# Two-layer transformer trunk: differential attention, convolution branch, gated feed-forward

A Trainium2 kernel in raw Bass, and a series of changes to it. Each change is traced through the code, then its result is given.

The sync engine streams weight units into four `raw` slots. For each unit the scalar engine writes a rounded copy to `w_hi`, the vector engine writes the remainder to `w_lo`, and the tensor engine multiplies both into a set of PSUM banks, usually one of the two alternating `acc` sets. `copy_acc` on the scalar engine moves one half of a set into `acc_lo`, and `sum_acc` on the vector engine adds the halves and frees the set through `acc_summed`. For each of a layer's three norms, squares collect in `square_sum`, `mean_square` reduces them on the tensor engine, `norm_start` adds epsilon, `norm_root` takes the reciprocal root and `norm_rstd` refines it. The sync, scalar, vector and tensor engines each walk the layers with their own `loop`, whose `Count` objects turn trip numbers into semaphore values, and the engines are ordered through semaphores alone.

## The inputs

The reference program's inputs, by name, type and shape:

~~~text
x: float32 [1, 256, 1024]
norm_ffn1_g: float32 [2, 1024]
ffn1_w_gate: float32 [2, 1024, 2816]
ffn1_w_up: float32 [2, 1024, 2816]
ffn1_w_down: float32 [2, 2816, 1024]
norm_mix_g: float32 [2, 1024]
w_in: float32 [2, 1024, 5120]
lambda_q1: float32 [2, 64]
lambda_k1: float32 [2, 64]
lambda_q2: float32 [2, 64]
lambda_k2: float32 [2, 64]
subln_g: float32 [2, 128]
rel_bias: float32 [32, 4]
conv_w: float32 [2, 3, 512]
w_branch_attn: float32 [2, 512, 1024]
w_branch_conv: float32 [2, 512, 1024]
w_out: float32 [2, 1024, 1024]
norm_ffn2_g: float32 [2, 1024]
ffn2_w_gate: float32 [2, 1024, 2816]
ffn2_w_up: float32 [2, 1024, 2816]
ffn2_w_down: float32 [2, 2816, 1024]
final_g: float32 [1024]
~~~

## The kernel

This version passes the check below. Parts that the changes do not touch are left out, as marked.

~~~python
import math
from contextlib import ExitStack, contextmanager
import numpy as np
import concourse.bass as bass
from concourse import mybir
F32 = mybir.dt.float32
F32R = mybir.dt.float32r
ACT = mybir.ActivationFunctionType
ALU = mybir.AluOpType
AX = mybir.AxisListType
P = 128
D_MODEL, SEQ, DEPTH = 1024, 256, 2
HEAD_DIM = 64
V_DIM = 2 * HEAD_DIM
ATTN_W = D_MODEL // 2
N_HEADS = ATTN_W // V_DIM
QK_W = N_HEADS * 2 * HEAD_DIM
CONV_W = D_MODEL // 2
CONV_K = 3
D_FF = (((8 * D_MODEL) // 3 + 255) // 256) * 256
NUM_BUCKETS = 32
MAX_EXACT = NUM_BUCKETS // 2
MAX_DISTANCE = 128
NORM_EPS = 1e-6
SUBLN_EPS = 1e-5
MASKED = -1.0e30
KT = D_MODEL // P
FT = D_FF // P
QT = SEQ // P
PAIR = 2
COLS = PAIR * P
UK = 4
RING = 4
LEAD = 3
ACCS = 2
IN_COLS = 2 * QK_W + ATTN_W + 3 * CONV_W + 2 * D_MODEL
GU_ITERS = FT // PAIR
DOWN_UNITS = -(-FT // UK)
DOWN_ITERS = KT // PAIR // 2
QKV_ITERS = (2 * QK_W + ATTN_W) // (2 * COLS)
CONV_T = CONV_W // P
HEAD_ITERS = N_HEADS
GATE_ITERS = IN_COLS // (2 * COLS) - QKV_ITERS - HEAD_ITERS
BRANCH_ITERS = KT // PAIR // 2
OUT_ITERS = KT // PAIR // 2
GU_UNITS, QKV_UNITS = 4, 4
DOWN_BODY = 2 * DOWN_UNITS
UNITS_LAYER = (2 * (GU_ITERS * GU_UNITS + DOWN_ITERS * DOWN_BODY)
               + 4 * (QKV_ITERS + HEAD_ITERS + GATE_ITERS + BRANCH_ITERS + OUT_ITERS))
SETS_LAYER = 2 * 2 * (GU_ITERS + DOWN_ITERS) + 2 * (QKV_ITERS + HEAD_ITERS + GATE_ITERS) \
    + 4 * BRANCH_ITERS + 2 * OUT_ITERS
COPIES_LAYER = SETS_LAYER - 4 * BRANCH_ITERS - 2 * OUT_ITERS
XPAIRS = KT // PAIR
NORMS_LAYER = 3
HEAD_STEPS = 6
STEPS_LAYER = 46
BIAS_ZERO = SEQ - 1
BIAS_LEN = SEQ + P
P_MIX, P_FFN2, P_NEXT, P_CONV, P_SUBLN, P_LAM = 0, KT, 2 * KT, 3 * KT, 3 * KT + CONV_K * CONV_T, \
    3 * KT + CONV_K * CONV_T + 1
PARS = P_LAM + 1
def lambda_init(layer):
    return 0.8 - 0.6 * math.exp(-0.3 * layer)
def bucket_places():
    n = np.arange(SEQ, dtype=np.int32)
    nf = np.maximum(n, MAX_EXACT).astype(np.float32)
    large = MAX_EXACT + (np.log(nf / np.float32(MAX_EXACT)) / np.float32(math.log(MAX_DISTANCE / MAX_EXACT))
                         * np.float32(NUM_BUCKETS - MAX_EXACT)).astype(np.int32)
    bucket = np.where(n < MAX_EXACT, n, np.minimum(large, NUM_BUCKETS - 1))
    places = np.zeros((NUM_BUCKETS, BIAS_LEN), np.float32)
    places[bucket, BIAS_ZERO - n] = 1.0
    return places
def at(t):
    return slice(t, t + PAIR) if isinstance(t, int) else bass.ds(t, PAIR)
class Count:
    def __init__(self, start=0):
        self.fixed, self.moving = start, 0
    def add(self, n=1):
        self.fixed += n
        return self.now
    @property
    def now(self):
        return self.moving + self.fixed
@contextmanager
def loop(eng, n, per, first=0):
    with eng.Fori(first, n) as i:
        before = {c: (c.fixed - first * step, c.moving) for c, step in per.items()}
        for c, step in per.items():
            c.fixed, c.moving = c.fixed - first * step, c.moving + i * step
        yield i
        for c, step in per.items():
            fixed, moving = before[c]
            assert c.fixed - fixed == step, (c.fixed - fixed, step)
            c.fixed, c.moving = fixed + n * step, moving
def wait(eng, *pairs):
    for _, value in pairs:
        if not isinstance(value, int):
            eng.compute_val(value)
    for sem, value in pairs:
        eng.wait_ge(sem, value)
def trunk(nc, x, norm_ffn1_g, ffn1_w_gate, ffn1_w_up, ffn1_w_down, norm_mix_g, w_in,
# ... lines 102 to 104 left out
    with ExitStack() as ctx:
        def sb(name, shape, dt=F32):
            return ctx.enter_context(nc.sbuf_tensor(name, [P, *shape], dt))
        def psum(name, shape):
            return ctx.enter_context(nc.psum_tensor(name, [P, *shape], F32))
        def sem(name):
            return ctx.enter_context(nc.semaphore(name))
# ... lines 112 to 125 left out
        y_tok = gates[:, KT:2 * KT, :].rearrange("p k n -> p (k n)").rearrange("p (t d) -> p t d", t=QT)
        bias = sb("bias", [N_HEADS, SEQ + P])
        acc_lo = [sb(f"acc_lo{s}", [PAIR, SEQ]) for s in range(ACCS)]
        sums = [sb(f"sum{s}", [PAIR, SEQ]) for s in range(ACCS)]
        ffn_store = sb("ffn_store", [2 * PAIR, SEQ])
        silu, hid = ffn_store[:, 0:PAIR, :], ffn_store[:, PAIR:, :]
        part = sb("part", [2 * PAIR, SEQ])
        square = sb("square", [PAIR, SEQ])
        square_sum = sb("square_sum", [PAIR, SEQ])
        mean_sq = sb("mean_sq", [SEQ])
        newton = sb("newton", [SEQ])
        inv = sb("inv", [SEQ])
        rstd = sb("rstd", [SEQ])
        half_rstd = sb("half_rstd", [SEQ])
        out_ms, out_inv, out_rstd = (sb(n, [QT]) for n in ("out_ms", "out_inv", "out_rstd"))
        KEYS = SEQ + P
        head_qkv = sb("head_qkv", [3, SEQ])
        logits, expo = (v[:, :, :].rearrange("p k n -> p (k n)")[:, 0:2 * KEYS].rearrange(
            "p (s k) -> p s k", s=2) for v in (ffn_store, part))
# ... lines 145 to 154 left out
        attn_ms = sb("attn_ms", [N_HEADS * QT])
        attn_inv = sb("attn_inv", [N_HEADS * QT])
        attn_rstd = sb("attn_rstd", [N_HEADS * QT])
        ident = sb("ident", [P])
        mean_ones = sb("mean_ones", [P])
        pars = sb("pars", [DEPTH, PARS])
        cur = sb("cur", [PARS])
        first_g = sb("first_g", [KT])
        eps = sb("eps", [1])
        table_probe = sb("table_probe", [4])
        lam_rows = sb("lam_rows", [4, DEPTH * HEAD_DIM])
        lam_prod = sb("lam_prod", [2, DEPTH * HEAD_DIM])
        lam_scratch = sb("lam_scratch", [2, DEPTH * HEAD_DIM])
        lam_sum = sb("lam_sum", [2 * DEPTH])
        lam_exp = sb("lam_exp", [2, DEPTH])
        lam_diff = sb("lam_diff", [DEPTH])
        table = sb("table", [N_HEADS])
        onehot = part[:, 0:PAIR, :].rearrange("p k n -> p (k n)")[:, 0:BIAS_LEN]
        table_hi = hm[:, 0, :].rearrange("p (h m) -> p h m", h=N_HEADS)
# ... lines 174 to 177 left out
        bias_dram = nc.dram_tensor("bias_scratch", (N_HEADS, P * BIAS_LEN), F32, kind="Internal").ap()
# ... lines 179 to 194 left out
        hi_split = sem("hi_split")
        lo_split = sem("lo_split")
        used = sem("used")
        acc_copied = sem("acc_copied")
        acc_summed = sem("acc_summed")
        gate_ready, silu_done, hid_ready, hid_hi, hid_lo = (sem(n) for n in (
            "gate_ready", "silu_done", "hid_ready", "hid_hi", "hid_lo"))
        x_new, squared, square_added, xg_ready, xm_hi, xm_lo = (sem(n) for n in (
            "x_new", "squared", "square_added", "xg_ready", "xm_hi", "xm_lo"))
        msq_summed, msq_ready, inv_ready = (sem(n) for n in ("msq_summed", "msq_ready", "inv_ready"))
        scored, max_ready, exp_done, prob_ready, prob_turned, prob_copied = (sem(n) for n in (
            "scored", "max_ready", "exp_done", "prob_ready", "prob_turned", "prob_copied"))
        proj_ready, head_copied = sem("proj_ready"), sem("head_copied")
        v_turned, v_copied, pv_done, pv_read = (sem(n) for n in ("v_turned", "v_copied", "pv_done", "pv_read"))
        attn_squared, attn_rstd_ready = sem("attn_squared"), sem("attn_rstd_ready")
        conv_in_ready, conv_started = sem("conv_in_ready"), sem("conv_started")
        out_rstd_ready, pars_ready, onehot_ready = (sem(n) for n in ("out_rstd_ready", "pars_ready", "onehot_ready"))
        attn_ms_ready, attn_inv_ready, attn_scaled, attn_turned, attn_gained, attn_hi = (sem(n) for n in (
            "attn_ms_ready", "attn_inv_ready", "attn_scaled", "attn_turned", "attn_gained", "attn_hi"))
# ... lines 214 to 224 left out
        def wide(v):
            return v.unsqueeze(1).to_broadcast([P, PAIR, SEQ])
        def columns(v):
            return v.rearrange("(k p) -> p k", p=P)
        def y_at(b, t):
            return y_tok[:, t, b * COLS:(b + 1) * COLS].rearrange("p (k d) -> p k d", k=PAIR)
        def turned_at(b, t):
            return side[b].rearrange("p (k t d) -> p k t d", k=PAIR, t=QT)[:, :, t]
        block = ctx.enter_context(nc.Block())
        @block.sync
        def _(sp):
            split = Count(1)
            slot = [0]
            def load(src):
                s = slot[0] % RING
                sp.lower_ap_dma(src)
                wait(sp, (lo_split, split.now))
                sp.dma_start(raw[:, s, 0:src.shape[1], :], src).then_inc(loaded[s], 16)
                split.add()
                slot[0] += 1
            def rows(w, l):
                return w[bass.ds(l, 1)].rearrange("o (k p) n -> p (o k) n", p=P)
            def full(w, l, col):
                for k in range(0, KT, UK):
                    load(rows(w, l)[:, k:k + UK, bass.ds(col, COLS)])
            def two_sets(l, wa, a, wb, b, in_turn=False):
                if not in_turn:
                    full(wa, l, a)
                    full(wb, l, b)
                    return
                for k in range(0, KT, UK):
                    load(rows(wa, l)[:, k:k + UK, bass.ds(a, COLS)])
                    load(rows(wb, l)[:, k:k + UK, bass.ds(b, COLS)])
            def down(w, l, col):
                for k in range(0, FT, UK):
                    load(rows(w, l)[:, k:min(k + UK, FT), bass.ds(col, COLS)])
            for b in range(2):
                half = slice(b * D_MODEL // 2, (b + 1) * D_MODEL // 2)
                sp.dma_start(x_tok[:, :, half],
                             x[0].rearrange("(t p) d -> p t d", p=P)[:, :, half]).then_inc(x_loaded[b], 16)
            with loop(sp, DEPTH, {split: UNITS_LAYER}) as l:
                two_sets(l, ffn1_w_gate, 0, ffn1_w_up, 0, in_turn=True)
                with loop(sp, GU_ITERS, {split: GU_UNITS}, 1) as i:
                    two_sets(l, ffn1_w_gate, i * COLS, ffn1_w_up, i * COLS)
                with loop(sp, DOWN_ITERS, {split: DOWN_BODY}) as i:
                    for j in range(2):
                        down(ffn1_w_down, l, i * (2 * COLS) + j * COLS)
                two_sets(l, w_in, 0, w_in, COLS, in_turn=True)
                with loop(sp, IN_COLS // (2 * COLS), {split: 4}, 1) as i:
                    two_sets(l, w_in, i * (2 * COLS), w_in, i * (2 * COLS) + COLS)
# ... lines 275 to 286 left out
            for n in range(LEAD):
                wait(sp, (lo_split, split.now + n))
                sp.sem_inc(loaded[n], 16)
            for b in (0, 2, 1, 3):
                sp.wait_ge(y_copied[b // 2], b % 2 + 1)
                sp.dma_start(out[0].rearrange("(t p) d -> p t d", p=P)[:, :, b * COLS:(b + 1) * COLS],
                             y_tok[:, :, b * COLS:(b + 1) * COLS]).then_inc(out_stored, 16)
            sp.wait_ge(out_stored, 16 * XPAIRS)
        @block.gpsimd
        def _(pool):
# ... lines 297 to 311 left out
            def par(l, at, src):
                pool.dma_start(pars[:, l, at:at + src.shape[1]], src,
                               allow_slow_non_contiguous=True).then_inc(pars_loaded, 16)
# ... lines 315 to 341 left out
        def _(act):
# ... lines 343 to 356 left out
            def hi(tiles=UK):
                s = slot[0] % RING
                wait(act, (loaded[s], loads.now + 16), (used, split.now + 1))
                nc.scalar.copy(w_hi[:, s, 0:tiles, :], raw[:, s, 0:tiles, :]).then_inc(hi_split, 1)
                split.add()
                slot[0] += 1
                if slot[0] % RING == 0:
                    loads.add(16)
            def copy_acc(units):
                s = sets.fixed % ACCS
                units_done.add(units)
                wait(act, (used, units_done.now), (acc_summed, sets.now + 1))
                nc.scalar.copy(acc_lo[s][:, :, :], acc[s][:, :, SEQ:2 * SEQ]).then_inc(acc_copied, 1)
                sets.add()
            def moving_x(t, moving):
                pair.add()
                wait(act, (x_new, pair.now))
                if moving:
                    act.reg_mov(spare, 0)
                nc.scalar.activation(square[:, :, :], xt[:, at(t), :], ACT.Square).then_inc(squared, 1)
                wait(act, (xg_ready, pair.now))
                if moving:
                    act.reg_mov(spare, 0)
                nc.scalar.copy(xm[:, at(t), 0:SEQ], xg[:, at(t), :]).then_inc(xm_hi, 1)
            def norm_root():
                norm.add()
                wait(act, (msq_ready, norm.now))
                nc.scalar.activation(inv[:, :], mean_sq[:, :], ACT.Abs_reciprocal_sqrt).then_inc(inv_ready, 1)
            def have_table(function):
                nc.scalar.activation(table_probe[:, probes.now:probes.now + 1], eps[:, :], function)
                probes.add()
            def two_sets(between=None):
                hi()
                hi()
                if between:
                    hi()
                    between()
                copy_acc(3 if between else 2)
                hi()
                if not between:
                    hi()
                copy_acc(1 if between else 2)
            def ffn():
                def gate_up(i, first):
                    hi()
                    hi()
                    if first:
                        hi()
                        norm_root()
                    copy_acc(3 if first else 2)
                    hi()
                    hidden.add()
                    wait(act, (gate_ready, hidden.now))
                    nc.scalar.activation(silu[:, :, :], sums[0][:, :, :], ACT.Silu).then_inc(silu_done, 1)
                    if not first:
                        hi()
                    copy_acc(1 if first else 2)
                    wait(act, (hid_ready, hidden.now))
                    if not first:
                        act.reg_mov(spare, 0)
                    nc.scalar.copy(hm[:, at(i * PAIR), 0:SEQ], hid[:, :, :]).then_inc(hid_hi, 1)
                gate_up(0, True)
                with loop(act, GU_ITERS, {split: 4, loads: 16, sets: 2, units_done: 4, hidden: 1}, 1) as i:
                    gate_up(i, False)
                with loop(act, DOWN_ITERS, {split: 12, loads: 48, sets: 2, units_done: 12, pair: 2}) as i:
                    for j in range(2):
                        for k in range(DOWN_UNITS):
                            u = k + LEAD
                            hi(FT - UK * (DOWN_UNITS - 1) if u == DOWN_UNITS - 1 else UK)
                        copy_acc(DOWN_UNITS)
                        moving_x(i * (2 * PAIR) + j * PAIR, True)
# ... lines 428 to 452 left out
            for h in range(N_HEADS):
                last = nc.scalar.copy(bias_rows[:, h, :], side[h][:, 0:BIAS_LEN])
            last.then_inc(bias_copied, 1)
            act.wait_ge(lam_multiplied, 1)
            for s in range(2):
                for l in range(DEPTH):
                    n = s * DEPTH + l
                    last = nc.scalar.activation(lam_scratch[:, s, l * HEAD_DIM:(l + 1) * HEAD_DIM],
                                                lam_prod[:, s, l * HEAD_DIM:(l + 1) * HEAD_DIM], ACT.Copy,
                                                accum_out=lam_sum[:, n:n + 1])
            last.then_inc(lam_summed, 1)
            act.wait_ge(lam_summed, 1)
            nc.scalar.activation(lam_exp[:, :, :], lam_sum[:, :].rearrange("p (s l) -> p s l", s=2),
                                 ACT.Exp).then_inc(lam_exped, 1)
            have_table(ACT.Silu)
            with loop(act, DEPTH, {split: UNITS_LAYER, loads: 4 * UNITS_LAYER, sets: SETS_LAYER,
                                   units_done: UNITS_LAYER, pair: 3 * XPAIRS, norm: NORMS_LAYER,
                                   hidden: 2 * GU_ITERS, head: N_HEADS, projs: 2 * QKV_ITERS, layers: 1,
                                   branch_pairs: XPAIRS}):
                ffn()
                two_sets(norm_root)
                with loop(act, QKV_ITERS, {split: 4, loads: 16, sets: 2, units_done: 4}, 1):
                    two_sets()
                projs.add(2 * QKV_ITERS)
                have_table(ACT.Exp)
                wait(act, (proj_ready, projs.now))
                nc.scalar.copy(head_qkv[:, :, :], proj[:, 0:3 * N_HEADS, :].rearrange(
                    "p (a h) n -> p h a n", a=3)[:, 0]).then_inc(head_copied, 1)
                with loop(act, HEAD_ITERS, {split: 4, loads: 16, sets: 2, units_done: 4, head: 1}) as h:
                    head.add()
                    hi()
                    hi()
                    wait(act, (v_turned, head.now))
                    nc.scalar.copy(v_tok[:, :, :].rearrange("p t d -> p (t d)"), v_ps).then_inc(v_copied, 1)
                    wait(act, (max_ready, head.now))
                    for t, (a, b) in enumerate(((SEQ, KEYS), (0, SEQ))):
                        for s in range(2):
# ... lines 490 to 496 left out
                    copy_acc(2)
                    wait(act, (prob_turned, head.now))
                    nc.scalar.copy(prob_t[:, :], prob_t_ps).then_inc(prob_copied, 1)
                    nc.scalar.copy(head_qkv[:, :, :], proj[:, 1:3 * N_HEADS + 1, :].rearrange(
# ... lines 501 to 588 left out
        def _(dve):
# ... lines 590 to 601 left out
            def own(ins):
                ins.then_inc(vec_step, 1)
                step.add()
                wait(dve, (vec_step, step.now))
            def lo(tiles=UK):
                s = slot[0] % RING
                wait(dve, (hi_split, split.now + 1))
                nc.vector.tensor_tensor(w_lo[:, s, 0:tiles, :], raw[:, s, 0:tiles, :], w_hi[:, s, 0:tiles, :],
                                        ALU.subtract).then_inc(lo_split, 1)
                split.add()
                slot[0] += 1
            def sum_acc():
                s = sets.fixed % ACCS
                sets.add()
                copies.add()
                wait(dve, (acc_copied, copies.now))
                nc.vector.tensor_tensor(sums[s][:, :, :], acc[s][:, :, 0:SEQ], acc_lo[s][:, :, :],
                                        ALU.add).then_inc(acc_summed, 1)
                wait(dve, (acc_summed, sets.now + ACCS))
                return sums[s][:, :, :]
            def take(out, banks, by, op, last_unit):
                sets.add()
                wait(dve, (used, last_unit))
                nc.vector.tensor_tensor(out, banks[:, :, 0:SEQ], by, op).then_inc(acc_summed, 1)
            def taken():
                wait(dve, (acc_summed, sets.now + ACCS))
            def moving_x(t, gains):
                pair.add()
                x_at, g_at, m_at = (v[:, at(t), :] for v in (xt, xg, xm))
                gain = gains.unsqueeze(2).to_broadcast([P, PAIR, SEQ])
                for ap in (x_at, g_at, gain, m_at[:, :, 0:SEQ], m_at[:, :, SEQ:2 * SEQ]):
                    dve.lower_ap(ap)
                wait(dve, (x_new, pair.now))
                nc.vector.tensor_tensor(g_at, x_at, gain, ALU.mult).then_inc(xg_ready, 1)
                wait(dve, (squared, pair.now))
                nc.vector.tensor_tensor(square_sum[:, :, :], square_sum[:, :, :], square[:, :, :],
                                        ALU.add).then_inc(square_added, 1)
                wait(dve, (xm_hi, pair.now))
                nc.vector.tensor_tensor(m_at[:, :, SEQ:2 * SEQ], g_at, m_at[:, :, 0:SEQ],
                                        ALU.subtract).then_inc(xm_lo, 1)
            def norm_start():
                norm.add()
                wait(dve, (msq_summed, norm.now))
                nc.vector.memset(square_sum[:, :, :], 0.0)
                nc.vector.tensor_scalar(mean_sq[:, :], msq_ps, NORM_EPS, None, ALU.add).then_inc(msq_ready, 1)
            def refine(result, start, square):
                t = newton[:, 0:square.shape[1]]
                own(nc.vector.scalar_tensor_tensor(out=t, in0=start, scalar=-0.5, in1=start, op0=ALU.mult,
                                                   op1=ALU.mult))
                own(nc.vector.tensor_tensor(t, t, square, ALU.mult))
                own(nc.vector.scalar_tensor_tensor(out=result, in0=t, scalar=1.5, in1=start, op0=ALU.add,
                                                   op1=ALU.mult))
            def norm_rstd():
                wait(dve, (inv_ready, norm.now))
                refine(rstd[:, :], inv[:, :], mean_sq[:, :])
            def scaled(target, by):
                summed = sum_acc()
                return nc.vector.tensor_tensor(target, summed, wide(by[:, :]), ALU.mult)
            def ffn(g_next, new_layer=None):
                def gate_up(i, first):
                    lo()
                    lo()
                    if first:
                        norm_start()
                        lo()
                    gate = sum_acc()
                    if first:
                        norm_rstd()
                        nc.vector.tensor_scalar(half_rstd[:, :], rstd[:, :], 0.5, None, ALU.mult)
                    nc.vector.tensor_tensor(gate, gate, wide(rstd[:, :]), ALU.mult).then_inc(gate_ready, 1)
                    lo()
                    if not first:
                        lo()
                    hidden.add()
                    h_at = hm[:, at(i * PAIR), :]
                    if not first:
                        for ap in (h_at[:, :, 0:SEQ], h_at[:, :, SEQ:2 * SEQ]):
                            dve.lower_ap(ap)
                    up = sum_acc()
                    wait(dve, (silu_done, hidden.now))
                    nc.vector.tensor_tensor(hid[:, :, :], up, silu[:, :, :],
                                            ALU.mult).then_inc(hid_ready, 1)
                    wait(dve, (hid_hi, hidden.now))
                    nc.vector.tensor_tensor(h_at[:, :, SEQ:2 * SEQ], hid[:, :, :], h_at[:, :, 0:SEQ],
                                            ALU.subtract).then_inc(hid_lo, 1)
                gate_up(0, True)
                with loop(dve, GU_ITERS, {split: 4, sets: 2, copies: 2, hidden: 1, step: 0}, 1) as i:
                    gate_up(i, False)
                if new_layer is not None:
                    par_at = pars[:, bass.ds(new_layer, 1), :].rearrange("p o n -> p (o n)")
                    dve.wait_ge(pars_ready, DEPTH)
                    nc.vector.tensor_copy(cur[:, :], par_at)
                with loop(dve, DOWN_ITERS, {split: 12, sets: 2, copies: 2, pair: 2, step: 2}) as i:
                    for j in range(2):
                        for k in range(DOWN_UNITS):
                            u = k + LEAD
                            lo(FT - UK * (DOWN_UNITS - 1) if u == DOWN_UNITS - 1 else UK)
                        t = i * (2 * PAIR) + j * PAIR
                        x_at = xt[:, at(t), :]
                        dve.lower_ap(x_at)
                        summed = sum_acc()
                        own(nc.vector.tensor_tensor(summed, summed, wide(half_rstd[:, :]),
                                                    ALU.mult))
                        nc.vector.tensor_tensor(x_at, x_at, summed, ALU.add).then_inc(x_new, 1)
                        moving_x(t, cur[:, bass.ds(i * (2 * PAIR) + (g_next + j * PAIR), PAIR)])
            dve.sem_inc(used, RING)
            dve.sem_inc(lo_split, RING)
            dve.sem_inc(acc_summed, ACCS)
            dve.sem_inc(pv_read, 1)
            dve.sem_inc(square_added, 1)
            dve.wait_ge(gain_loaded, 16)
            for first in range(0, XPAIRS, 2):
                for p in (first, first + 1):
                    dve.wait_ge(x_new, p + 1)
                    nc.vector.tensor_tensor(
# ... lines 717 to 729 left out
                    nc.vector.tensor_tensor(xm[:, at(p * PAIR), SEQ:2 * SEQ], xg[:, at(p * PAIR), :],
                                            xm[:, at(p * PAIR), 0:SEQ], ALU.subtract).then_inc(xm_lo, 1)
                lo()
            for p, more in enumerate((square, acc_lo[0], acc_lo[1]), 1):
                dve.wait_ge(squared, p + 1)
                dve.wait_ge(square_added, p)
                nc.vector.tensor_tensor(square_sum[:, :, :], square_sum[:, :, :], more[:, :, :],
                                        ALU.add).then_inc(square_added, 1)
            pair.add(XPAIRS)
            with loop(dve, DEPTH, {split: UNITS_LAYER, sets: SETS_LAYER, copies: COPIES_LAYER, pair: 3 * XPAIRS, norm: NORMS_LAYER,
                                   hidden: 2 * GU_ITERS, head: N_HEADS, layers: 1, branch_pairs: XPAIRS,
                                   gated: 2 * BRANCH_ITERS, step: STEPS_LAYER}) as l:
                ffn(P_MIX, l)
                def two_pairs(i, first):
                    lo()
                    lo()
                    if first:
                        norm_start()
                        lo()
                    for j in range(2):
                        p_at = proj[:, at(i * (2 * PAIR) + j * PAIR), :]
                        if not first:
                            dve.lower_ap(p_at)
                        summed = sum_acc()
                        if first and j == 0:
                            norm_rstd()
                        nc.vector.tensor_tensor(p_at, summed, wide(rstd[:, :]), ALU.mult).then_inc(proj_ready, 1)
                        if j == 0:
                            lo()
                            if not first:
                                lo()
                two_pairs(0, True)
                with loop(dve, QKV_ITERS, {split: 4, sets: 2, copies: 2}, 1) as i:
                    two_pairs(i, False)
                dve.wait_ge(bias_loaded, 32)
                with loop(dve, HEAD_ITERS, {split: 4, sets: 2, copies: 2, head: 1, step: HEAD_STEPS}) as h:
                    head.add()
                    b_at = bias[:, bass.ds(h, 1), :].to_broadcast([P, 2, KEYS])
                    dve.lower_ap(b_at)
                    wait(dve, (scored, head.now))
                    own(nc.vector.scalar_tensor_tensor(out=logits[:, :, :], in0=score[:, :, 0:KEYS],
                                                       scalar=HEAD_DIM ** -0.5, in1=b_at, op0=ALU.mult,
# ... lines 772 to 777 left out
                    lo()
                    wait(dve, (exp_done, head.now))
                    own(nc.vector.reciprocal(row_inv[:, :, :], row_sum[:, :, :]))
                    own(nc.vector.tensor_scalar(lam_inv[:, :], row_inv[:, :, 1], cur[:, P_LAM:P_LAM + 1], None,
# ... lines 782 to 797 left out
                def gate_pair(i, j):
                    t = (HEAD_ITERS + i) * 2 * PAIR + j * PAIR
                    scaled(late[:, t:t + PAIR, :], rstd)
                def taps(k):
                    d = CONV_K - 1 - k
                    for t in range(CONV_T):
                        tap = P_CONV + k * CONV_T + t
                        last = nc.vector.scalar_tensor_tensor(
                            out=conv[:, t, d:], in0=conv_in[:, t, 0:SEQ - d], scalar=cur[:, tap:tap + 1],
                            in1=conv[:, t, d:], op0=ALU.mult, op1=ALU.add)
                    own(last)
# ... lines 809 to 844 left out
                with loop(dve, BRANCH_ITERS, {split: 4, sets: 4, branch_pairs: 2, gated: 2}) as i:
                    before = split.now - LEAD + RING
                    for g in range(2):
                        gated.add()
                        for j in range(2):
# ... lines 850 to 854 left out
                            if j == 0:
                                wait(dve, (gates_done, gated.now))
                            if g == 0:
                                wait(dve, (lo_split, split.now + RING))
# ... lines 859 to 864 left out
                    for j in range(2):
                        branch_pairs.add()
                        m_at = merged[:, bass.ds(i * (2 * PAIR) + j * PAIR, PAIR), :]
                        for ap in (m_at[:, :, 0:SEQ], m_at[:, :, SEQ:2 * SEQ]):
                            dve.lower_ap(ap)
                        wait(dve, (merged_hi, branch_pairs.now))
                        nc.vector.tensor_tensor(m_at[:, :, SEQ:2 * SEQ], part[:, j * PAIR:(j + 1) * PAIR, :],
                                                m_at[:, :, 0:SEQ], ALU.subtract).then_inc(merged_lo, 1)
# ... lines 873 to 875 left out
                        for _ in range(2 if i else 3 - 2 * j):
                            lo()
                        t = (2 * i + j) * PAIR
                        x_at = xt[:, at(t), :]
                        take(x_at, acc[sets.fixed % ACCS], x_at, ALU.add,
                             before + (2 * (j + 1) if i else 3 + j))
                        taken()
                        dve.sem_inc(x_new, 1)
                        moving_x(t, cur[:, P_FFN2 + t:P_FFN2 + t + PAIR])
                ffn(P_NEXT)
            wait(dve, (msq_summed, norm.now + 1))
            nc.vector.tensor_scalar(out_ms[:, :], out_msq_ps, NORM_EPS, None, ALU.add).then_inc(msq_ready, 1)
            wait(dve, (inv_ready, norm.now + 1))
            refine(out_rstd[:, :], out_inv[:, :], out_ms[:, :])
            dve.sem_inc(out_rstd_ready, 1)
            for b in range(2, XPAIRS):
                dve.wait_ge(y_turned, b + 1)
                for t in range(QT):
                    last = nc.vector.tensor_scalar(y_at(b, t), turned_at(b, t), out_rstd[:, t:t + 1], None, ALU.mult)
                last.then_inc(y_copied[1], 1)
        @block.tensor
        def _(pe):
# ... lines 898 to 906 left out
            slot = [0]
            def multiply(banks, x_tiles, first, last, *needs, halves=True):
                r = slot[0] % RING
                wait(pe, *needs, (hi_split, unit.now + 1), (lo_split, unit.now + 1 + RING))
                ends = len(x_tiles) - 1
                for k, x in enumerate(x_tiles):
                    for m in range(PAIR):
                        cols = slice(m * P, (m + 1) * P)
                        if halves:
                            nc.tensor.matmul(banks[:, m, :], w_hi[:, r, k, cols], x[:, 0:2 * SEQ],
                                             start=first and k == 0, stop=False, skip_group_check=True)
                        else:
                            for at_x in (0, SEQ):
                                nc.tensor.matmul(banks[:, m, 0:SEQ], w_hi[:, r, k, cols], x[:, at_x:at_x + SEQ],
                                                 start=first and k == 0 and at_x == 0, stop=False,
                                                 skip_group_check=True)
                    for m in range(PAIR):
                        cols = slice(m * P, (m + 1) * P)
                        mm = nc.tensor.matmul(banks[:, m, 0:SEQ], w_lo[:, r, k, cols], x[:, 0:SEQ],
                                              start=False, stop=last and k == ends, skip_group_check=True)
                mm.then_inc(used, 1)
                unit.add()
                slot[0] += 1
            def new_set(banks=None, ahead=ACCS):
                banks = acc[sets.fixed % ACCS] if banks is None else banks
                sets.add()
                wait(pe, (acc_summed, sets.now + ACCS - ahead))
                return banks
            def two_sets(tiles, made, count, in_turn=False, between=None, halves=True):
                banks = [None, None]
                order = [(j, n) for n in range(2) for j in range(2)] if in_turn else \
                    [(j, n) for j in range(2) for n in range(2)]
                for j, n in order:
                    if n == 0:
                        banks[j] = new_set()
                    if between and (j, n) == (0, 1):
                        between()
                    multiply(banks[j], [tiles[:, n * UK + k, :] for k in range(UK)], n == 0, n == 1,
                             (made, count.now - (1 - n) * UK // PAIR), halves=halves)
            def mean_square():
                wait(pe, (square_added, pairs.now), (bias_copied, 1))
                for m in range(PAIR):
                    mm = nc.tensor.matmul(msq_ps, mean_ones[:, :], square_sum[:, m, :], start=(m == 0),
                                          stop=(m == PAIR - 1))
                mm.then_inc(msq_summed, 1)
                norm.add()
            def normed_sets(iterations):
                two_sets(xm, xm_lo, pairs, True, mean_square)
                with loop(pe, iterations, {unit: 4, sets: 2}, 1):
                    two_sets(xm, xm_lo, pairs)
            def ffn():
                normed_sets(GU_ITERS)
                hidden.add(GU_ITERS)
                with loop(pe, DOWN_ITERS, {unit: 12, sets: 2}):
                    for _ in range(2):
                        s = new_set()
                        for n in range(DOWN_UNITS):
                            tiles = range(n * UK, min((n + 1) * UK, FT))
                            multiply(s, [hm[:, k, :] for k in tiles], n == 0, n == DOWN_UNITS - 1,
                                     (hid_lo, hidden.now - (FT - 1 - tiles[-1]) // PAIR))
                pairs.add(XPAIRS)
            pe.wait_ge(ident_ready, 1)
            for b in range(XPAIRS):
                pe.wait_ge(x_loaded[b // 2], 16)
                for k in range(2):
                    for t in range(QT):
                        col = (k * QT + t) * P
                        kt = 2 * b + k
                        mm = nc.tensor.transpose(acc[b // 2][:, b % 2, col:col + P],
                                                 x_tok[:, t, kt * P:(kt + 1) * P], ident[:, :])
                mm.then_inc(x_turned, 1)
            pairs.add(XPAIRS)
            pe.wait_ge(table_ready, 1)
            pe.wait_ge(onehot_ready, 1)
            for h in range(N_HEADS):
                for n, part_of in enumerate((table_hi, table_lo)):
                    mm = nc.tensor.matmul(side[h][:, 0:BIAS_LEN], part_of[0:NUM_BUCKETS, h, :],
                                          onehot_r[0:NUM_BUCKETS, :], start=n == 0, stop=n == 1)
            mm.then_inc(bias_spread, 1)
            pe.wait_ge(x_new, XPAIRS)
            with loop(pe, DEPTH, {unit: UNITS_LAYER, sets: SETS_LAYER, norm: NORMS_LAYER, pairs: 3 * XPAIRS,
                                  hidden: 2 * GU_ITERS, head: N_HEADS, layers: 1,
                                  branch_pairs: XPAIRS, mixes: 2}):
                ffn()
                normed_sets(QKV_ITERS)
                def first_unit():
                    multiply(new_set(), [xm[:, k, :] for k in range(UK)], True, False)
                def other_units():
                    multiply(acc[(sets.fixed - 1) % ACCS], [xm[:, k, :] for k in range(UK, KT)], False, True)
                    first_unit()
                    multiply(acc[(sets.fixed - 1) % ACCS], [xm[:, k, :] for k in range(UK, KT)], False, True)
                first_unit()
                with loop(pe, HEAD_ITERS, {unit: 4, sets: 2, head: 1}):
                    head.add()
                    wait(pe, (head_copied, head.now + layers.now))
                    for sm in range(2):
                        half = slice(sm * HEAD_DIM, (sm + 1) * HEAD_DIM)
                        nc.tensor.matmul(score[:, sm, 0:SEQ], head_qkv[half, 0, P:SEQ], head_qkv[half, 1, :],
                                         start=True, stop=True)
                        mm = nc.tensor.matmul(score[:, sm, SEQ:KEYS], head_qkv[half, 0, 0:P],
                                              head_qkv[half, 1, 0:P], start=True, stop=True)
                    mm.then_inc(scored, 1)
                    wait(pe, (pv_read, head.now))
                    for t in range(QT):
                        mm = nc.tensor.transpose(v_ps[:, t * V_DIM:(t + 1) * V_DIM],
                                                 head_qkv[:, 2, t * P:(t + 1) * P], ident[:, :])
                    mm.then_inc(v_turned, 1)
                    other_units()
                    wait(pe, (prob_ready, head.now))
                    for b in range(KEYS // P):
                        mm = nc.tensor.transpose(prob_t_ps[:, b * P:(b + 1) * P], prob[:, b * P:(b + 1) * P],
# ... lines 1018 to 1062 left out
_INS = ["x", "norm_ffn1_g", "ffn1_w_gate", "ffn1_w_up", "ffn1_w_down", "norm_mix_g", "w_in", "lambda_q1",
        "lambda_k1", "lambda_q2", "lambda_k2", "subln_g", "rel_bias", "conv_w", "w_branch_attn",
        "w_branch_conv", "w_out", "norm_ffn2_g", "ffn2_w_gate", "ffn2_w_up", "ffn2_w_down", "final_g"]
def kernel(**inputs):
# ... lines 1067 to 1072 left out
    for name in _INS + ["places"]:
        a = bucket_places() if name == "places" else _np.ascontiguousarray(inputs[name])
        arrays[f"in_{name}_dram"] = a
        args.append(nc.dram_tensor(f"in_{name}_dram", a.shape, _mybir.dt.from_np(a.dtype), kind="ExternalInput").ap())
    out = nc.dram_tensor("out_0_dram", (1, SEQ, D_MODEL), F32, kind="ExternalOutput").ap()
# ... lines 1078 to 1081 left out
~~~

## The check

Each version is built for the chip and then run in the instruction-level simulator with its race detector on. The run must end, and the outputs must be finite and agree with the reference within bounds. A version can fail by a data race (a PSUM bank conflict among them), a semaphore race, a deadlock, NaN or inf, wrong values, a read of memory that it has not written, or a refusal by the build. The simulator fills memory that was never written with NaN and refuses most reads of bytes that still belong to an earlier tile.

## Change 1, to the kernel above

~~~diff
--- before.py
+++ after.py
@@ -132,6 +132,7 @@
         part = sb("part", [2 * PAIR, SEQ])
         square = sb("square", [PAIR, SEQ])
         square_sum = sb("square_sum", [PAIR, SEQ])
+        square_one = sb("square_one", [SEQ])
         mean_sq = sb("mean_sq", [SEQ])
         newton = sb("newton", [SEQ])
         inv = sb("inv", [SEQ])
@@ -201,6 +202,7 @@
             "gate_ready", "silu_done", "hid_ready", "hid_hi", "hid_lo"))
         x_new, squared, square_added, xg_ready, xm_hi, xm_lo = (sem(n) for n in (
             "x_new", "squared", "square_added", "xg_ready", "xm_hi", "xm_lo"))
+        square_joined = sem("square_joined")
         msq_summed, msq_ready, inv_ready = (sem(n) for n in ("msq_summed", "msq_ready", "inv_ready"))
         scored, max_ready, exp_done, prob_ready, prob_turned, prob_copied = (sem(n) for n in (
             "scored", "max_ready", "exp_done", "prob_ready", "prob_turned", "prob_copied"))
@@ -390,8 +392,9 @@
                 hi()
                 if between:
                     hi()
+                copy_acc(3 if between else 2)
+                if between:
                     between()
-                copy_acc(3 if between else 2)
                 hi()
                 if not between:
                     hi()
@@ -402,8 +405,9 @@
                     hi()
                     if first:
                         hi()
+                    copy_acc(3 if first else 2)
+                    if first:
                         norm_root()
-                    copy_acc(3 if first else 2)
                     hi()
                     hidden.add()
                     wait(act, (gate_ready, hidden.now))
@@ -651,6 +655,10 @@
                 own(nc.vector.tensor_tensor(t, t, square, ALU.mult))
                 own(nc.vector.scalar_tensor_tensor(out=result, in0=t, scalar=1.5, in1=start, op0=ALU.add,
                                                    op1=ALU.mult))
+            def join_squares():
+                wait(dve, (square_added, pair.now))
+                nc.vector.tensor_tensor(square_one[:, :], square_sum[:, 0, :], square_sum[:, 1, :],
+                                        ALU.add).then_inc(square_joined, 1)
             def norm_rstd():
                 wait(dve, (inv_ready, norm.now))
                 refine(rstd[:, :], inv[:, :], mean_sq[:, :])
@@ -662,10 +670,10 @@
                     lo()
                     lo()
                     if first:
-                        norm_start()
                         lo()
                     gate = sum_acc()
                     if first:
+                        norm_start()
                         norm_rstd()
                         nc.vector.tensor_scalar(half_rstd[:, :], rstd[:, :], 0.5, None, ALU.mult)
                     nc.vector.tensor_tensor(gate, gate, wide(rstd[:, :]), ALU.mult).then_inc(gate_ready, 1)
@@ -704,6 +712,7 @@
                                                     ALU.mult))
                         nc.vector.tensor_tensor(x_at, x_at, summed, ALU.add).then_inc(x_new, 1)
                         moving_x(t, cur[:, bass.ds(i * (2 * PAIR) + (g_next + j * PAIR), PAIR)])
+                join_squares()
             dve.sem_inc(used, RING)
             dve.sem_inc(lo_split, RING)
             dve.sem_inc(acc_summed, ACCS)
@@ -736,6 +745,7 @@
                 nc.vector.tensor_tensor(square_sum[:, :, :], square_sum[:, :, :], more[:, :, :],
                                         ALU.add).then_inc(square_added, 1)
             pair.add(XPAIRS)
+            join_squares()
             with loop(dve, DEPTH, {split: UNITS_LAYER, sets: SETS_LAYER, copies: COPIES_LAYER, pair: 3 * XPAIRS, norm: NORMS_LAYER,
                                    hidden: 2 * GU_ITERS, head: N_HEADS, layers: 1, branch_pairs: XPAIRS,
                                    gated: 2 * BRANCH_ITERS, step: STEPS_LAYER}) as l:
@@ -744,7 +754,6 @@
                     lo()
                     lo()
                     if first:
-                        norm_start()
                         lo()
                     for j in range(2):
                         p_at = proj[:, at(i * (2 * PAIR) + j * PAIR), :]
@@ -752,6 +761,7 @@
                             dve.lower_ap(p_at)
                         summed = sum_acc()
                         if first and j == 0:
+                            norm_start()
                             norm_rstd()
                         nc.vector.tensor_tensor(p_at, summed, wide(rstd[:, :]), ALU.mult).then_inc(proj_ready, 1)
                         if j == 0:
@@ -882,6 +892,7 @@
                         taken()
                         dve.sem_inc(x_new, 1)
                         moving_x(t, cur[:, P_FFN2 + t:P_FFN2 + t + PAIR])
+                join_squares()
                 ffn(P_NEXT)
             wait(dve, (msq_summed, norm.now + 1))
             nc.vector.tensor_scalar(out_ms[:, :], out_msq_ps, NORM_EPS, None, ALU.add).then_inc(msq_ready, 1)
@@ -939,16 +950,14 @@
                 for j, n in order:
                     if n == 0:
                         banks[j] = new_set()
-                    if between and (j, n) == (0, 1):
+                    if between and (j, n) == (1, 1):
                         between()
                     multiply(banks[j], [tiles[:, n * UK + k, :] for k in range(UK)], n == 0, n == 1,
                              (made, count.now - (1 - n) * UK // PAIR), halves=halves)
             def mean_square():
-                wait(pe, (square_added, pairs.now), (bias_copied, 1))
-                for m in range(PAIR):
-                    mm = nc.tensor.matmul(msq_ps, mean_ones[:, :], square_sum[:, m, :], start=(m == 0),
-                                          stop=(m == PAIR - 1))
-                mm.then_inc(msq_summed, 1)
+                wait(pe, (square_joined, norm.now + 1), (bias_copied, 1))
+                nc.tensor.matmul(msq_ps, mean_ones[:, :], square_one[:, :], start=True,
+                                 stop=True).then_inc(msq_summed, 1)
                 norm.add()
             def normed_sets(iterations):
                 two_sets(xm, xm_lo, pairs, True, mean_square)
~~~

The change has `join_squares` add the two halves of `square_sum` into `square_one`, reduces `mean_square` to one matmul placed before the last unit, and moves `norm_start` and `norm_root` behind `sum_acc` and `copy_acc`. Two things are to be checked: whether `square_joined` reaches `norm.now + 1` with a complete `square_one` before each `mean_square`, and whether the reordered waits on `acc_copied`, `msq_summed` and `msq_ready` form no cycle.

`join_squares` is called once after the prologue adds and three times per layer: at the end of each `ffn` and before `ffn(P_NEXT)`. `NORMS_LAYER` is 3. The first call waits for `square_added` at 4, which one `sem_inc` and three prologue adds supply, and each later call waits for its own `pair.now`, so `square_one` is complete for each `norm.now + 1`. As for the waits, `copy_acc(3 if first else 2)` needs three units, all ahead of `mean_square`, and a set freed by earlier increments of `acc_summed`; then `sum_acc`, `norm_start` and `norm_root` follow in turn, without a circle.

The prologue loop over `(square, acc_lo[0], acc_lo[1])` has the vector engine read `acc_lo[0]` at p = 2. The first `copy_acc` overwrites it. Its `acc_summed` wait is met by `dve.sem_inc(acc_summed, ACCS)`, and its `used` wait by three units. Those units need `xm_lo` at 4 and `lo_split` at 7. By `u = k + LEAD` splitting runs three units ahead, and no `lo` stands between the adds and `ffn`, so both counts are reached before the adds.

`norm_root`, whose `msq_ready` depends on the finished sums, now follows the write. The Trainium skill (Trainium Architecture — The Big Picture) says engines synchronize only through semaphores; none orders this write behind that read.

Verdict: it fails with a data race.

Result: the version failed with a data race.

~~~text
RaceCondition: Single-core race (core 0)
WRITE(acc_lo0) without proper synchronization with prior op READ(acc_lo0) which is DVE instruction #15, but this WRITE is only synchronized with DVE instructions through #13.
Prior Instruction I-1779 : DVE TensorTensor wait:S[square_added]>=2 out=[dt.float32@square_sum_set:[[512, 128], [1, 512]]] in=[dt.float32@square_sum_set:[[512, 128], [1, 512]], dt.float32@acc_lo0_set:[[512, 128], [1, 512]]] op=AluOpType.add  update:S[square_added]++1
Current Instruction I-734 : ACT TensorCopy wait:S[acc_summed]>=R[Activation_tmp_730] out=[dt.float32@acc_lo0_set:[[512, 128], [1, 512]]] in=[dt.float32@acc0_set+256:[[1024, 128], [512, 2], [1, 256]]]  update:S[acc_copied]++1
~~~

## Change 2, to the kernel above

~~~diff
--- before.py
+++ after.py
@@ -736,9 +736,7 @@
                 nc.vector.tensor_tensor(square_sum[:, :, :], square_sum[:, :, :], more[:, :, :],
                                         ALU.add).then_inc(square_added, 1)
             pair.add(XPAIRS)
-            with loop(dve, DEPTH, {split: UNITS_LAYER, sets: SETS_LAYER, copies: COPIES_LAYER, pair: 3 * XPAIRS, norm: NORMS_LAYER,
-                                   hidden: 2 * GU_ITERS, head: N_HEADS, layers: 1, branch_pairs: XPAIRS,
-                                   gated: 2 * BRANCH_ITERS, step: STEPS_LAYER}) as l:
+            for l in range(DEPTH):
                 ffn(P_MIX, l)
                 def two_pairs(i, first):
                     lo()
~~~

The change replaces the vector engine's `loop` over `DEPTH` with a Python `for`, so both layers are traced and `l` is a plain integer. Two things are to be checked: whether every counter the vector engine waits on or advances enters the second layer with the value that `loop` gave it, and whether `slot[0] % RING` and `sets.fixed % ACCS` choose the same buffers there as the other engines do.

`loop` gives trip i the offset `i * step` and asserts `c.fixed - fixed == step`. The removed header listed steps of 192 (`split`), 84 (`sets`), 72 (`copies`), 12 (`pair`), 3 (`norm`), 22 (`hidden`), 4 (`head`, `branch_pairs`, `gated`), 1 (`layers`) and 46 (`step`). In the Python `for`, the body's own `add` calls and the inner loops, which leave `fixed + n * step`, put exactly these amounts into `fixed`. Layer two therefore waits for the same values, and `norm.now + 1` after the layers is unchanged.

`slot[0]` is a plain number that each `lo` advances. One traced body holds 4 + 4 + 12 = 20 calls in each `ffn`, 8 through `two_pairs`, 4 in the head loop, 4 in the branch loop and 8 in the output part; `UNITS_LAYER` allots 4 to a gate iteration. All are multiples of `RING` = 4, so layer two starts on the slot that the other engines' loops reuse. `sets.fixed` grows by 84, an even number, so `% ACCS` agrees too. `if new_layer is not None` accepts `l` = 0, and `par_at` picks layers 0 and 1.

Verdict: it passes the check.

Result: the version passed the check.

## Change 3, to the kernel above

~~~diff
--- before.py
+++ after.py
@@ -984,9 +984,7 @@
                                           onehot_r[0:NUM_BUCKETS, :], start=n == 0, stop=n == 1)
             mm.then_inc(bias_spread, 1)
             pe.wait_ge(x_new, XPAIRS)
-            with loop(pe, DEPTH, {unit: UNITS_LAYER, sets: SETS_LAYER, norm: NORMS_LAYER, pairs: 3 * XPAIRS,
-                                  hidden: 2 * GU_ITERS, head: N_HEADS, layers: 1,
-                                  branch_pairs: XPAIRS, mixes: 2}):
+            for _ in range(DEPTH):
                 ffn()
                 normed_sets(QKV_ITERS)
                 def first_unit():
~~~

The change replaces the tensor engine's `loop` over `DEPTH` with a Python `for`, so the layer body is traced twice while the other engines keep their loops. Two things are to be checked: whether `slot[0] % RING` and `sets.fixed % ACCS` select the same `w_hi`, `w_lo` and `acc` buffers in both layers, and whether each tensor-engine counter carries into the second layer the value its semaphore will reach.

Each `multiply` advances `slot[0]` and `unit` by one, and a layer has `UNITS_LAYER` = 192 units. An inner `loop` is traced once, so the traced count is 192 less whole trips of 4 or 12 units: `{unit: 4, sets: 2}`, `{unit: 12, sets: 2}`, and 4 for the remaining iterations in `UNITS_LAYER`. What is left is a multiple of `RING` = 4. The second copy of the body starts on the same `w_hi` and `w_lo` slot that the other engines' loops reuse. `sets.fixed` enters 84 higher, an even number, so `sets.fixed % ACCS` picks the same `acc`.

`loop` added `i * step` in layer two; the Python `for` carries the same step in `fixed`. The first `mean_square` there waits for `square_added` at 4 + 12 = 16. The vector engine supplies 1 by `sem_inc`, 3 in the prologue and 12 from `moving_x`: four in each `ffn` and four in the output part. The first down product there ends on `hid_lo` at 22 + 11 = 33, and three `ffn` calls of 11 `gate_up` trips give that. `new_set` waits 84 higher, matched by 84 `acc_summed` increments per layer. The waits stay reachable and exact.

Verdict: it passes the check.

Result: the version passed the check.

## Change 4, on top of change 3

~~~diff
--- before.py
+++ after.py
@@ -161,7 +161,7 @@
         cur = sb("cur", [PARS])
         first_g = sb("first_g", [KT])
         eps = sb("eps", [1])
-        table_probe = sb("table_probe", [4])
+        table_probe = sb("table_probe", [1 + 3 * DEPTH])
         lam_rows = sb("lam_rows", [4, DEPTH * HEAD_DIM])
         lam_prod = sb("lam_prod", [2, DEPTH * HEAD_DIM])
         lam_scratch = sb("lam_scratch", [2, DEPTH * HEAD_DIM])
@@ -262,7 +262,7 @@
                 half = slice(b * D_MODEL // 2, (b + 1) * D_MODEL // 2)
                 sp.dma_start(x_tok[:, :, half],
                              x[0].rearrange("(t p) d -> p t d", p=P)[:, :, half]).then_inc(x_loaded[b], 16)
-            with loop(sp, DEPTH, {split: UNITS_LAYER}) as l:
+            for l in range(DEPTH):
                 two_sets(l, ffn1_w_gate, 0, ffn1_w_up, 0, in_turn=True)
                 with loop(sp, GU_ITERS, {split: GU_UNITS}, 1) as i:
                     two_sets(l, ffn1_w_gate, i * COLS, ffn1_w_up, i * COLS)
@@ -465,10 +465,7 @@
             nc.scalar.activation(lam_exp[:, :, :], lam_sum[:, :].rearrange("p (s l) -> p s l", s=2),
                                  ACT.Exp).then_inc(lam_exped, 1)
             have_table(ACT.Silu)
-            with loop(act, DEPTH, {split: UNITS_LAYER, loads: 4 * UNITS_LAYER, sets: SETS_LAYER,
-                                   units_done: UNITS_LAYER, pair: 3 * XPAIRS, norm: NORMS_LAYER,
-                                   hidden: 2 * GU_ITERS, head: N_HEADS, projs: 2 * QKV_ITERS, layers: 1,
-                                   branch_pairs: XPAIRS}):
+            for _ in range(DEPTH):
                 ffn()
                 two_sets(norm_root)
                 with loop(act, QKV_ITERS, {split: 4, loads: 16, sets: 2, units_done: 4}, 1):
@@ -736,15 +733,12 @@
                 nc.vector.tensor_tensor(square_sum[:, :, :], square_sum[:, :, :], more[:, :, :],
                                         ALU.add).then_inc(square_added, 1)
             pair.add(XPAIRS)
-            with loop(dve, DEPTH, {split: UNITS_LAYER, sets: SETS_LAYER, copies: COPIES_LAYER, pair: 3 * XPAIRS, norm: NORMS_LAYER,
-                                   hidden: 2 * GU_ITERS, head: N_HEADS, layers: 1, branch_pairs: XPAIRS,
-                                   gated: 2 * BRANCH_ITERS, step: STEPS_LAYER}) as l:
+            for l in range(DEPTH):
                 ffn(P_MIX, l)
                 def two_pairs(i, first):
                     lo()
                     lo()
                     if first:
-                        norm_start()
                         lo()
                     for j in range(2):
                         p_at = proj[:, at(i * (2 * PAIR) + j * PAIR), :]
@@ -752,6 +746,7 @@
                             dve.lower_ap(p_at)
                         summed = sum_acc()
                         if first and j == 0:
+                            norm_start()
                             norm_rstd()
                         nc.vector.tensor_tensor(p_at, summed, wide(rstd[:, :]), ALU.mult).then_inc(proj_ready, 1)
                         if j == 0:
~~~

The change unrolls the remaining `DEPTH` loops in Python, widens `table_probe` to `1 + 3 * DEPTH` columns, and moves `norm_start` in `two_pairs` from before the third `lo` to after the first `sum_acc`. Two things are to be checked: whether `table_probe` has a column for every traced `have_table` call, and whether `acc_copied` and `msq_ready` can both be reached given the order of `norm_root` and `copy_acc` in `two_sets`.

In the version it starts from, the four columns of `table_probe` cover the `have_table(ACT.Silu)` before the layers and at most three calls in a body traced once. Two traced bodies need at most 1 + 3 · 2 = 7 columns, and `1 + 3 * DEPTH` is 7.

For the second place, take the first layer's entry to `two_pairs(0, True)`. The feed-forward has made 11 · 2 copies in `gate_up` and 4 in the down loop, so `acc_copied` is 26; `msq_ready` is 1. The scalar engine's `two_sets(norm_root)` issues three `hi`, then `between()`, then `copy_acc(3 if between else 2)`. The vector engine now issues three `lo`, then `sum_acc`, then `norm_start`.

`sum_acc` waits for `acc_copied` at 27. That increment belongs to the `copy_acc` behind `norm_root`, which waits for `msq_ready` at 2. That increment belongs to `norm_start`, behind the waiting `sum_acc`. The Trainium skill (PSUM — Partial Sum Buffer) states that the ScalarE and VectorE queues are strict FIFO, so neither engine passes its wait. The tensor engine's `mean_square` touches neither semaphore, and both engines stay parked.

Verdict: it deadlocks.

Result: the version deadlocked.

~~~text
DeadlockException: Deadlock detected!
simulate(): machine quiescent with 7 timeline(s) still parked — deadlock:
  Core 0: DVE waits for ACT, ACT waits for DVE.
  The program has branches, so an instruction said to be still to come may never run.
  Core 0: DVE is stuck at I-2879 (TensorTensor, kernel.py:615): acc_copied (Sem116) is 26 and must be >= 27. ACT I-1201 (TensorCopy, kernel.py:369) would add 1, but comes 2 instructions after I-1198, where ACT is stuck; 41 more instructions would add to it.
  Core 0: ACT is stuck at I-1198 (Activation, kernel.py:384): msq_ready (Sem130) is 1 and must be >= 2. DVE I-2883 (TensorScalarPtr, kernel.py:643) would add 1, but comes 3 instructions after I-2879, where DVE is stuck; 5 more instructions would add to it.
[cut]
~~~

## Change 5, on top of change 2

~~~diff
--- before.py
+++ after.py
@@ -132,6 +132,7 @@
         part = sb("part", [2 * PAIR, SEQ])
         square = sb("square", [PAIR, SEQ])
         square_sum = sb("square_sum", [PAIR, SEQ])
+        square_one = sb("square_one", [SEQ])
         mean_sq = sb("mean_sq", [SEQ])
         newton = sb("newton", [SEQ])
         inv = sb("inv", [SEQ])
@@ -201,6 +202,7 @@
             "gate_ready", "silu_done", "hid_ready", "hid_hi", "hid_lo"))
         x_new, squared, square_added, xg_ready, xm_hi, xm_lo = (sem(n) for n in (
             "x_new", "squared", "square_added", "xg_ready", "xm_hi", "xm_lo"))
+        square_joined = sem("square_joined")
         msq_summed, msq_ready, inv_ready = (sem(n) for n in ("msq_summed", "msq_ready", "inv_ready"))
         scored, max_ready, exp_done, prob_ready, prob_turned, prob_copied = (sem(n) for n in (
             "scored", "max_ready", "exp_done", "prob_ready", "prob_turned", "prob_copied"))
@@ -390,8 +392,9 @@
                 hi()
                 if between:
                     hi()
+                copy_acc(3 if between else 2)
+                if between:
                     between()
-                copy_acc(3 if between else 2)
                 hi()
                 if not between:
                     hi()
@@ -402,8 +405,10 @@
                     hi()
                     if first:
                         hi()
+                        wait(act, (square_joined, norm.now + 1))
+                    copy_acc(3 if first else 2)
+                    if first:
                         norm_root()
-                    copy_acc(3 if first else 2)
                     hi()
                     hidden.add()
                     wait(act, (gate_ready, hidden.now))
@@ -651,6 +656,10 @@
                 own(nc.vector.tensor_tensor(t, t, square, ALU.mult))
                 own(nc.vector.scalar_tensor_tensor(out=result, in0=t, scalar=1.5, in1=start, op0=ALU.add,
                                                    op1=ALU.mult))
+            def join_squares():
+                wait(dve, (square_added, pair.now))
+                nc.vector.tensor_tensor(square_one[:, :], square_sum[:, 0, :], square_sum[:, 1, :],
+                                        ALU.add).then_inc(square_joined, 1)
             def norm_rstd():
                 wait(dve, (inv_ready, norm.now))
                 refine(rstd[:, :], inv[:, :], mean_sq[:, :])
@@ -662,10 +671,10 @@
                     lo()
                     lo()
                     if first:
-                        norm_start()
                         lo()
                     gate = sum_acc()
                     if first:
+                        norm_start()
                         norm_rstd()
                         nc.vector.tensor_scalar(half_rstd[:, :], rstd[:, :], 0.5, None, ALU.mult)
                     nc.vector.tensor_tensor(gate, gate, wide(rstd[:, :]), ALU.mult).then_inc(gate_ready, 1)
@@ -742,7 +751,6 @@
                     lo()
                     lo()
                     if first:
-                        norm_start()
                         lo()
                     for j in range(2):
                         p_at = proj[:, at(i * (2 * PAIR) + j * PAIR), :]
@@ -750,6 +758,7 @@
                             dve.lower_ap(p_at)
                         summed = sum_acc()
                         if first and j == 0:
+                            norm_start()
                             norm_rstd()
                         nc.vector.tensor_tensor(p_at, summed, wide(rstd[:, :]), ALU.mult).then_inc(proj_ready, 1)
                         if j == 0:
@@ -880,6 +889,7 @@
                         taken()
                         dve.sem_inc(x_new, 1)
                         moving_x(t, cur[:, P_FFN2 + t:P_FFN2 + t + PAIR])
+                join_squares()
                 ffn(P_NEXT)
             wait(dve, (msq_summed, norm.now + 1))
             nc.vector.tensor_scalar(out_ms[:, :], out_msq_ps, NORM_EPS, None, ALU.add).then_inc(msq_ready, 1)
@@ -937,16 +947,14 @@
                 for j, n in order:
                     if n == 0:
                         banks[j] = new_set()
-                    if between and (j, n) == (0, 1):
+                    if between and (j, n) == (1, 1):
                         between()
                     multiply(banks[j], [tiles[:, n * UK + k, :] for k in range(UK)], n == 0, n == 1,
                              (made, count.now - (1 - n) * UK // PAIR), halves=halves)
             def mean_square():
-                wait(pe, (square_added, pairs.now), (bias_copied, 1))
-                for m in range(PAIR):
-                    mm = nc.tensor.matmul(msq_ps, mean_ones[:, :], square_sum[:, m, :], start=(m == 0),
-                                          stop=(m == PAIR - 1))
-                mm.then_inc(msq_summed, 1)
+                wait(pe, (square_joined, norm.now + 1), (bias_copied, 1))
+                nc.tensor.matmul(msq_ps, mean_ones[:, :], square_one[:, :], start=True,
+                                 stop=True).then_inc(msq_summed, 1)
                 norm.add()
             def normed_sets(iterations):
                 two_sets(xm, xm_lo, pairs, True, mean_square)
~~~

The change makes `mean_square` read `square_one`, written by a new `join_squares` and signalled through `square_joined`, and moves `norm_start` and `norm_root` behind `sum_acc` and `copy_acc`. Two things are to be checked: whether the reordered waits on `acc_copied`, `msq_summed` and `msq_ready` form no cycle, and whether a `join_squares` call precedes each `mean_square`, so that `square_joined` reaches every `norm.now + 1` waited for.

`copy_acc` waits on `used` and `acc_summed` alone, and `norm_root` now comes after it. On the vector engine `sum_acc` takes that copy, and `norm_start` then waits for `msq_summed` from a `mean_square` placed after three units. Both engines handle `acc_copied` before `msq_ready`, so these three waits form no circle among themselves.

The diff holds one call of `join_squares()`, before `ffn(P_NEXT)`. None follows the prologue adds and none stands inside `ffn`. With `DEPTH` = 2, `square_joined` can reach 2, while three `mean_square` calls per layer ask for values up to 6. The very first request already fails: in layer one's opening `gate_up`, `wait(act, (square_joined, norm.now + 1))` asks for 1 while the count is 0.

The scalar engine stops there, before its first `copy_acc`, so `acc_copied` stays 0. Its three `hi` calls let the vector engine pass three `lo`, after which `sum_acc` waits for `acc_copied` at 1. The first `join_squares` lies behind that `sum_acc`, past the feed-forward and the mixing part. The tensor engine also stops at `mean_square`, needing `square_joined` at 1. The circle is closed; the later shortage in the count is never reached.

Verdict: it deadlocks.

Result: the version deadlocked.

~~~text
DeadlockException: Deadlock detected!
simulate(): machine quiescent with 6 timeline(s) still parked — deadlock:
  Core 0: ACT waits for DVE, DVE waits for ACT.
  The program has branches, so an instruction said to be still to come may never run.
  Core 0: ACT is stuck at I-5755 (FusedRegOps, just before kernel.py:371): square_joined (Sem129) is 0 and must be >= 1. DVE I-2458 (TensorTensor, kernel.py:661) would add 1, but comes 259 instructions after I-1792, where DVE is stuck; 1 more instruction would add to it.
  Core 0: DVE is stuck at I-1792 (TensorTensor, kernel.py:623): acc_copied (Sem116) is 0 and must be >= 1. ACT I-739 (TensorCopy, kernel.py:371) would add 1, but comes 2 instructions after I-5755, where ACT is stuck; 23 more instructions would add to it.
[cut]
~~~
